# Dilated projections in half-bank passes, differential scores computed for two heads at once, and the PE, ACT and DVE order around them

A Trainium2 kernel in raw Bass, reviewed for correctness before it was run.

## The reference

~~~python
import math
import jax, jax.numpy as jnp
from jax import lax
import numpy as np
D_MODEL = 1024
BATCH = 1
SEQ = 256
DEPTH = 1
HEAD_DIM = 64
N_DIFF_HEADS = D_MODEL // HEAD_DIM // 2
DIFF_QK_DIM = HEAD_DIM // 2
N_DIL_HEADS = D_MODEL // HEAD_DIM // 2
N_HEADS_TOTAL = N_DIFF_HEADS + N_DIL_HEADS
MIX_WIDTH = N_HEADS_TOTAL * HEAD_DIM
DIL_PATTERNS = ((128, 1), (512, 4), (2048, 16))
Q_BLOCK = 128
N_EXPERTS = 32
TOP_K = 4
D_FF = D_MODEL
SWIGLU_LIMIT = 7.0
SWIGLU_ALPHA = 1.702
MOE_BLOCK = 256
NORM_EPS = 1e-5
DIFF_Q_COLS = N_DIFF_HEADS * 2 * DIFF_QK_DIM
DIFF_K_COLS = N_DIFF_HEADS * 2 * DIFF_QK_DIM
DIFF_V_COLS = N_DIFF_HEADS * HEAD_DIM
DIL_Q_COLS = N_DIL_HEADS * HEAD_DIM
DIL_K_COLS = N_DIL_HEADS * HEAD_DIM
DIL_V_COLS = N_DIL_HEADS * HEAD_DIM
IN_COLS = DIFF_Q_COLS + DIFF_K_COLS + DIFF_V_COLS + DIL_Q_COLS + DIL_K_COLS + DIL_V_COLS
kernel_name = "hybrid_diffattn_dilated_moe_block"
def rms_norm(x, w):
    xf = x.astype(jnp.float32)
    y = xf * lax.rsqrt(jnp.mean(xf * xf, axis=-1, keepdims=True) + NORM_EPS)
    return (y * w.astype(jnp.float32)).astype(x.dtype)
def alibi_slopes(n):
    return jnp.exp2(-8.0 * jnp.arange(1, n + 1, dtype=jnp.float32) / n)
def diff_attention(q, k, v, slopes, lam):
    S = q.shape[1]
    scale = DIFF_QK_DIM ** -0.5
    outs = []
    for i in range(S // Q_BLOCK):
        q0 = i * Q_BLOCK
        kend = q0 + Q_BLOCK
        qb, kb, vb = q[:, q0:kend], k[:, :kend], v[:, :kend]
        s = jnp.einsum('bqhmd,bkhmd->bhmqk', qb, kb,
                       preferred_element_type=jnp.float32) * scale
        dist = (q0 + jnp.arange(Q_BLOCK))[:, None] - jnp.arange(kend)[None, :]
        s = s - slopes[None, :, None, None, None] * dist.astype(jnp.float32)
        s = jnp.where(dist >= 0, s, -jnp.inf)
        p = jax.nn.softmax(s, axis=-1)
        pd = p[:, :, 0] - lam * p[:, :, 1]
        outs.append(jnp.einsum('bhqk,bkhd->bqhd', pd.astype(v.dtype), vb))
    return jnp.concatenate(outs, axis=1)
def dilated_pattern(q, k, v, slopes, window, dilation):
    B, S, H, Dh = q.shape
    L = S // dilation
    W = window // dilation
    nb = -(-L // W)
    Lp = nb * W
    N = B * dilation
    def to_sub(t):
        t = t.reshape(B, L, dilation, H, Dh).transpose(0, 2, 1, 3, 4).reshape(N, L, H, Dh)
        return jnp.pad(t, ((0, 0), (0, Lp - L), (0, 0), (0, 0)))
    qs, ks, vs = to_sub(q), to_sub(k), to_sub(v)
    qb = qs.reshape(N, nb, W, H, Dh)
    def kv_blocks(t):
        prev = jnp.pad(t, ((0, 0), (W, 0), (0, 0), (0, 0)))[:, :Lp].reshape(N, nb, W, H, Dh)
        cur = t.reshape(N, nb, W, H, Dh)
        return jnp.concatenate([prev, cur], axis=2)
    kb, vb = kv_blocks(ks), kv_blocks(vs)
    s = jnp.einsum('nbqhd,nbkhd->nbhqk', qb, kb,
                   preferred_element_type=jnp.float32) * (Dh ** -0.5)
    dist = jnp.arange(W)[:, None] - jnp.arange(2 * W)[None, :] + W
    kpos = (jnp.arange(nb) * W - W)[:, None] + jnp.arange(2 * W)[None, :]
    valid = ((dist >= 0) & (dist <= W))[None, :, :] & (kpos >= 0)[:, None, :]
    s = s - slopes[None, None, :, None, None] * (dist * dilation).astype(jnp.float32)
    s = jnp.where(valid[None, :, None, :, :], s, -jnp.inf)
    lse = jax.nn.logsumexp(s, axis=-1)
    p = jnp.exp(s - lse[..., None])
    o = jnp.einsum('nbhqk,nbkhd->nbqhd', p.astype(v.dtype), vb)
    o = o.reshape(N, Lp, H, Dh)[:, :L]
    o = o.reshape(B, dilation, L, H, Dh).transpose(0, 2, 1, 3, 4).reshape(B, S, H, Dh)
    lse = lse.transpose(0, 1, 3, 2).reshape(N, Lp, H)[:, :L]
    lse = lse.reshape(B, dilation, L, H).transpose(0, 2, 1, 3).reshape(B, S, H)
    return o, lse
def dilated_attention(q, k, v, slopes):
    outs, lses = [], []
    for window, dilation in DIL_PATTERNS:
        o, l = dilated_pattern(q, k, v, slopes, window, dilation)
        outs.append(o)
        lses.append(l)
    wts = jax.nn.softmax(jnp.stack(lses, axis=0), axis=0)
    o = jnp.sum(wts[..., None] * jnp.stack(outs, axis=0).astype(jnp.float32), axis=0)
    return o.astype(q.dtype)
def moe_ffn(h, router_w, router_b, w_gate_up, b_gate_up, w_down, b_down):
    Bb, S, D = h.shape
    T = Bb * S
    xf = h.reshape(T, D)
    logits = (xf @ router_w + router_b).astype(jnp.float32)
    top_v, top_i = lax.top_k(logits, TOP_K)
    gates = jax.nn.softmax(top_v, axis=-1)
    flat_e = top_i.reshape(-1)
    flat_t = jnp.arange(T * TOP_K, dtype=jnp.int32) // TOP_K
    flat_g = gates.reshape(-1)
    order = jnp.argsort(flat_e)
    se = flat_e[order]
    counts = jnp.bincount(flat_e, length=N_EXPERTS)
    starts = jnp.cumsum(counts) - counts
    pcounts = (counts + MOE_BLOCK - 1) // MOE_BLOCK * MOE_BLOCK
    pends = jnp.cumsum(pcounts)
    pstarts = pends - pcounts
    dest = pstarts[se] + jnp.arange(T * TOP_K) - starts[se]
    n_blocks = -(-(T * TOP_K + N_EXPERTS * (MOE_BLOCK - 1)) // MOE_BLOCK)
    R = n_blocks * MOE_BLOCK
    row_tok = jnp.full((R,), T, dtype=jnp.int32).at[dest].set(flat_t[order])
    row_gate = jnp.zeros((R,), dtype=h.dtype).at[dest].set(flat_g[order].astype(h.dtype))
    block_e = jnp.minimum(jnp.searchsorted(pends, jnp.arange(n_blocks) * MOE_BLOCK, side='right'),
                          N_EXPERTS - 1)
    x_pad = jnp.concatenate([xf, jnp.zeros((1, D), xf.dtype)], axis=0)
    def expert_block(args):
        tok, g, e = args
        xb = x_pad[tok]
        gu = xb @ w_gate_up[e] + b_gate_up[e]
        gate, up = gu[:, :D_FF], gu[:, D_FF:]
        gate = jnp.minimum(gate, SWIGLU_LIMIT)
        up = jnp.clip(up, -SWIGLU_LIMIT, SWIGLU_LIMIT)
        act = (up + 1.0) * (gate * jax.nn.sigmoid(SWIGLU_ALPHA * gate))
        return (act @ w_down[e] + b_down[e]) * g[:, None]
    out_rows = lax.map(expert_block, (row_tok.reshape(n_blocks, MOE_BLOCK),
                                      row_gate.reshape(n_blocks, MOE_BLOCK), block_e))
    y = jax.ops.segment_sum(out_rows.reshape(R, D), row_tok, num_segments=T + 1)[:T]
    return y.reshape(Bb, S, D)
def setup_inputs(seed: int = 0) -> dict:
    key = jax.random.key(seed)
    ks = jax.random.split(key, 18)
    f32 = jnp.float32
    nrm = lambda k, shape, scale: jax.random.normal(k, shape, f32) * scale
    return {
        "x": nrm(ks[0], (BATCH, SEQ, D_MODEL), 1.0),
        "attn_norm_w": 1.0 + nrm(ks[1], (DEPTH, D_MODEL), 0.02),
        "w_in": nrm(ks[2], (DEPTH, D_MODEL, IN_COLS), D_MODEL ** -0.5),
        "diff_lambda_q1": nrm(ks[3], (DEPTH, DIFF_QK_DIM), 0.1),
        "diff_lambda_k1": nrm(ks[4], (DEPTH, DIFF_QK_DIM), 0.1),
        "diff_lambda_q2": nrm(ks[5], (DEPTH, DIFF_QK_DIM), 0.1),
        "diff_lambda_k2": nrm(ks[6], (DEPTH, DIFF_QK_DIM), 0.1),
        "diff_subln_w": 1.0 + nrm(ks[7], (DEPTH, HEAD_DIM), 0.02),
        "w_out": nrm(ks[8], (DEPTH, MIX_WIDTH, D_MODEL), MIX_WIDTH ** -0.5),
        "ffn_norm_w": 1.0 + nrm(ks[9], (DEPTH, D_MODEL), 0.02),
        "router_w": nrm(ks[10], (DEPTH, D_MODEL, N_EXPERTS), D_MODEL ** -0.5),
        "router_b": nrm(ks[11], (DEPTH, N_EXPERTS), 0.01),
        "w_gate_up": nrm(ks[12], (DEPTH, N_EXPERTS, D_MODEL, 2 * D_FF), D_MODEL ** -0.5),
        "b_gate_up": nrm(ks[13], (DEPTH, N_EXPERTS, 2 * D_FF), 0.01),
        "w_down": nrm(ks[14], (DEPTH, N_EXPERTS, D_FF, D_MODEL), D_FF ** -0.5),
        "b_down": nrm(ks[15], (DEPTH, N_EXPERTS, D_MODEL), 0.01),
        "final_norm_w": 1.0 + nrm(ks[16], (D_MODEL,), 0.02),
    }
def reference(x, attn_norm_w, w_in, diff_lambda_q1, diff_lambda_k1, diff_lambda_q2,
              diff_lambda_k2, diff_subln_w, w_out, ffn_norm_w, router_w, router_b,
              w_gate_up, b_gate_up, w_down, b_down, final_norm_w):
    B, S, _ = x.shape
    slopes = alibi_slopes(N_HEADS_TOTAL)
    diff_slopes = slopes[0::2]
    dil_slopes = slopes[1::2]
    split_at = list(np.cumsum([DIFF_Q_COLS, DIFF_K_COLS, DIFF_V_COLS,
                               DIL_Q_COLS, DIL_K_COLS])[:])
    for l in range(DEPTH):
        h = rms_norm(x, attn_norm_w[l])
        proj = h @ w_in[l]
        dq, dk, dv, lq, lk, lv = jnp.split(proj, split_at, axis=-1)
        dq = dq.reshape(B, S, N_DIFF_HEADS, 2, DIFF_QK_DIM)
        dk = dk.reshape(B, S, N_DIFF_HEADS, 2, DIFF_QK_DIM)
        dv = dv.reshape(B, S, N_DIFF_HEADS, HEAD_DIM)
        lam_init = 0.8 - 0.6 * math.exp(-0.3 * l)
        lam = (jnp.exp(jnp.sum(diff_lambda_q1[l] * diff_lambda_k1[l]).astype(jnp.float32))
               - jnp.exp(jnp.sum(diff_lambda_q2[l] * diff_lambda_k2[l]).astype(jnp.float32))
               + lam_init)
        o_diff = diff_attention(dq, dk, dv, diff_slopes, lam)
        o_diff = rms_norm(o_diff, diff_subln_w[l]) * (1.0 - lam_init)
        lq = lq.reshape(B, S, N_DIL_HEADS, HEAD_DIM)
        lk = lk.reshape(B, S, N_DIL_HEADS, HEAD_DIM)
        lv = lv.reshape(B, S, N_DIL_HEADS, HEAD_DIM)
        o_dil = dilated_attention(lq, lk, lv, dil_slopes)
        mix = jnp.concatenate([o_diff.reshape(B, S, DIFF_V_COLS),
                               o_dil.reshape(B, S, DIL_V_COLS)], axis=-1)
        x = x + mix @ w_out[l]
        x = x + moe_ffn(rms_norm(x, ffn_norm_w[l]), router_w[l], router_b[l],
                        w_gate_up[l], b_gate_up[l], w_down[l], b_down[l])
    return rms_norm(x, final_norm_w)
_drawn_inputs = setup_inputs
def setup_inputs(seed=0):
    import zlib
    import numpy as np
    out = dict(_drawn_inputs(seed))
    spreads = {}
    factors = {'b_gate_up': 8.0, 'b_down': 8.0, 'final_norm_w': 2.858}
    for name, (base, spread) in spreads.items():
        noise = np.random.default_rng([zlib.crc32(name.encode()), seed]).standard_normal(out[name].shape)
        drawn = base * np.exp(spread * noise) if base else spread * noise
        out[name] = __import__('jax').numpy.asarray(drawn.astype(out[name].dtype))
    for name, factor in factors.items():
        out[name] = (out[name] * factor).astype(out[name].dtype)
    return out
~~~

## The kernel before

This version passed the check below.

Parts that the change does not touch are left out, as marked.

~~~python
import numpy as np
import concourse.bass as bass
from concourse import mybir
from concourse.alu_op_type import AluOpType as ALU
from contextlib import ExitStack
F32 = mybir.dt.float32
I32 = mybir.dt.int32
U32 = mybir.dt.uint32
BF16 = mybir.dt.bfloat16
ACT = mybir.ActivationFunctionType
AX = mybir.AxisListType
P = 128
T, D = 256, 1024
TT = T // P
KT = D // P
HD = 64
NH = 8
DK = HD // 2
EPS = 1e-5
LAM_INIT = 0.8 - 0.6
NE, TOPK, FF = 32, 4, 1024
LIMIT, ALPHA = 7.0, 1.702
CAP = 64
PAIRS = NE // 2
ROUNDS = T // CAP
SLOPES = [2.0 ** (-8.0 * (i + 1) / (2 * NH)) for i in range(2 * NH)]
FAR = 1e30
WS = 2048
GUN, DNN = 8, 2
FIRST = 3
SCRATCH = 256
EXTRA = 3
def moe_block(nc, x, attn_norm_w, w_in, lq1, lk1, lq2, lk2, subln_w, w_out, ffn_norm_w, router_w, router_b,
              w_gate_up, b_gate_up, w_down, b_down, final_norm_w, out):
    ctx = ExitStack()
    with ctx:
        def sb(name, shape, dt=F32):
            return ctx.enter_context(nc.sbuf_tensor(name, shape, dt))
        def sem(name):
            return ctx.enter_context(nc.semaphore(name))
# ... lines 41 to 62 left out
        NB = 2 * FF + D
# ... lines 64 to 81 left out
        ones = part(5120 + P // 2, P // 2).bitcast(BF16)
        lam_rows = part(2048, 4 * DK).rearrange("p (v d) -> p v d", v=4)
        prm_rows = part(3584, P)[0:16, :]
        dist_int = part(4352, 384).bitcast(I32)
# ... lines 86 to 107 left out
        psum = ctx.enter_context(nc.psum_tensor("psum", [P, 8, 512], F32))
# ... lines 109 to 115 left out
        w_in_first = [sem(f"w_in_first{i}") for i in range(2)]
        w_in_in = [sem(f"w_in_in{i}") for i in range(12)]
        w_out_in = [sem(f"w_out_in{i}") for i in range(4)]
        gu_in = [sem(f"gu_in{i}") for i in range(GUN)]
# ... lines 120 to 138 left out
        rs_ready = sem("rs_ready")
        consts = sem("consts")
        h_ready = sem("h_ready")
        prmT_done = sem("prmT_done")
        prm_ready = sem("prm_ready")
        bias_split = sem("bias_split")
        hT_done = sem("hT_done")
        hT_ready_v = sem("hT_ready_v")
        hT_ready_a = sem("hT_ready_a")
        diag_ready = sem("diag_ready")
        rs_row_done = sem("rs_row_done")
        ones_made = sem("ones_made")
        dqk_used = sem("dqk_used")
        dv_done = sem("dv_done")
        eq_used = sem("eq_used")
        ek_done = sem("ek_done")
        ev_used = sem("ev_used")
        qk_ready = sem("qk_ready")
        v_ready = sem("v_ready")
        lam_sum = sem("lam_sum")
        lam_exp = sem("lam_exp")
        scores_done = sem("scores_done")
        scores_read = sem("scores_read")
        max_ready = sem("max_ready")
        exp_done = sem("exp_done")
        probs_ready = sem("probs_ready")
        sums_ready = sem("sums_ready")
        probsT_done = sem("probsT_done")
        probsT_ready = sem("probsT_ready")
        pv_done = sem("pv_done")
        pv_read = sem("pv_read")
# ... lines 170 to 194 left out
        sig_ready = sem("sig_ready")
        act_ready = sem("act_ready")
        bias_sel_ready = sem("bias_sel_ready")
        selT_done = sem("selT_done")
        combT_ready = sem("combT_ready")
        actT_done = sem("actT_done")
        actT_ready = sem("actT_ready")
        yrow_ready = sem("yrow_ready")
        dve_loop = sem("dve_loop")
        bias_used = sem("bias_used")
        sig_top = sem("sig_top")
        acc_done = sem("acc_done")
        tok = "b (a p) d -> p (b a) d"
        TURN_AT = {4: 0, 6: 1, 8: 2, 10: 3}
        PAIR_AT = {11: 4, 13: 5, 15: 6}
        DQK, DV, EQ, EK, EV = range(5)
        FILL = {0: [(DV, k) for k in range(4, KT)], 1: [(EQ, 2), (EQ, 3)], 2: [(EQ, 4), (EQ, 5), (EQ, 6)],
                3: [(EQ, 7), (EK, 0), (EK, 1)], 4: [(EK, 2), (EK, 3), (EK, 4)], 5: [(EK, 5), (EK, 6), (EK, 7)],
                6: [(EV, 0), (EV, 1)], 7: [(EV, 2), (EV, 3), (EV, 4)], 8: [(EV, 5), (EV, 6), (EV, 7)]}
        OUT = {9: [(0, 1), (0, 0)], 10: [(1, 0)], 11: [(2, 0)], 12: [(3, 0)], 13: [(1, 1)], 14: [(4, 0)], 15: [(5, 0)]}
        block = ctx.enter_context(nc.Block())
        @block.sync
        def _(sp):
            xv = x.rearrange(tok, p=P)
            for a in range(TT):
                sp.dma_start(xres[:, a, :], xv[:, a, :]).then_inc(x_in[a], 16)
            w_in_v = w_in.rearrange("o (k p) c -> p (o k) c", p=P)
            for k in range(2):
                sp.dma_start(gu_ring[:, 0, D * k:D * (k + 1)], w_in_v[:, k, 0:D]).then_inc(w_in_first[k], 16)
            for g in range(3):
                if g == 1:
                    for q in range(3):
                        rows = bias_rows[NE * q:NE * (q + 1), :]
                        sp.dma_start(rows[:, 0:2 * FF], b_gate_up[0, :, :]).then_inc(bias_in, 16)
                        sp.dma_start(rows[:, 2 * FF:NB], b_down[0, :, :]).then_inc(bias_in, 16)
                    for i, v in enumerate((lq1, lk1, lq2, lk2)):
                        sp.dma_start(lam_rows[:, i, :], v.broadcast_to([P, DK])).then_inc(small_in, 16)
                    sp.dma_start(rb[:, :], router_b.broadcast_to([P, NE])).then_inc(small_in, 16)
                for q in range(g == 0, 4):
                    s = 4 * g + q
                    sp.dma_start(gu_ring[:, s, :].rearrange("p (k c) -> p k c", k=2),
                                 w_in_v[:, 2 * q:2 * q + 2, D * g:D * (g + 1)]).then_inc(w_in_in[s], 16)
            w_out_v = w_out.rearrange("o (k p) c -> p (o k) c", p=P)
            gu_v = w_gate_up[0, :, :, :].rearrange("e (q p j) c -> p e q (j c)", p=P, j=2)
# ... lines 239 to 241 left out
            def load_gu(e, half, q):
                s = 4 * half + q
                w = gu_v[:, e, q, :] if e < 4 else gu_v4[:, e, q // 2, 2 * WS * (q % 2):2 * WS * (q % 2 + 1)]
                sp.dma_start(gu_ring[:, 2 * s:2 * s + 2, :].rearrange("p j c -> p (j c)"), w).then_inc(gu_in[s], 16)
            def load_wide(e, half, q):
                r = GUN * half + 4 * q
                sp.dma_start(gu_ring[:, r:r + 4, :].rearrange("p (e j) c -> p e (j c)", e=1),
                             gu_v4[:, bass.ds(e, 1), q, :]).then_inc(gu_wide[2 * half + q], 16)
            def load_dn(e, half, q):
# ... lines 251 to 253 left out
            for s in range(GUN):
                if s == 2:
                    load_dn(1, 1, 0)
                    sp.wait_ge(bias_split, 1)
                    for q in range(4):
                        sp.dma_start(dn_ring[:, q, :].rearrange("p (k c) -> p k c", k=2),
                                     w_out_v[:, 2 * q:2 * q + 2, :]).then_inc(w_out_in[q], 16)
                if s < 6:
                    sp.wait_ge((dqk_used, eq_used, ev_used)[s // 2], 2 * (s % 2) + 2)
                elif s == 6:
                    sp.wait_ge(ev_used, 4)
                    sp.wait_ge(scores_done, NH)
                else:
                    sp.wait_ge(scores_done, 2 * NH)
                    sp.wait_ge(pv_done, NH)
                    sp.wait_ge(mixT_done, NH)
# ... lines 270 to 286 left out
            def gu_part(e, k, value):
                sp.wait_ge(gu_used, value)
                sp.dma_start(gu_ring[:, k, :], gu_v[:, e, k // 2, WS * (k % 2):WS * (k % 2 + 1)]).then_inc(gu_in[k // 2], 16)
            for k in range(6):
                gu_part(2, k, k + 1)
# ... lines 292 to 333 left out
            sp.wait_ge(gu_used, j * GUN - 1 + EXTRA)
            sp.dma_start(gu_ring[:, 12, :], last4[:, 0, :]).then_inc(gu_tail[0], 16)
            sp.dma_start(gu_ring[:, 13, :], last4[:, 1, :]).then_inc(gu_tail[1], 16)
            sp.wait_ge(gu_used, j * GUN + EXTRA)
            sp.dma_start(gu_ring[:, 14, :], last4[:, 2, :]).then_inc(gu_tail[2], 16)
            sp.dma_start(gu_ring[:, 15, 0:FF], last4[:, 3, 0:FF]).then_inc(gu_tail[3], 16)
            sp.dma_start(gu_ring[:, 15, FF:WS], last4[:, 3, FF:WS]).then_inc(gu_tail[4], 16)
            sp.wait_ge(dn_used, j * (2 * DNN))
            sp.dma_start(dn_odd[:, 0, :], dn_v[:, NE - 1, 0, 0:WS]).then_inc(dn_tail[0], 16)
# ... lines 343 to 355 left out
        def _(pool):
# ... lines 357 to 395 left out
            link(nc.gpsimd.memset(ones, 1.0))
            nc.gpsimd.affine_select(out=tri, in_=ones, compare_op=ALU.is_gt, fill=0.0, base=0,
                                    pattern=[[1, P]], channel_multiplier=-1).then_inc(tri_made, 1)
            for a in range(TT):
# ... lines 400 to 403 left out
        def _(act):
# ... lines 405 to 411 left out
            for b, turned in ((0, KT + 2), (2, KT + 6)):
# ... lines 413 to 418 left out
                for k in (2 * b, 2 * b + 1):
                    nc.scalar.activation(hT[:, k, :], bank[4 + b][:, T * (k % 2):T * (k % 2 + 1)], ACT.Copy,
                                         scale=prm[:, k:k + 1]).then_inc(hT_ready_a, 1)
            act.wait_ge(lam_sum, 1)
            nc.scalar.activation(st[:, 6:8], st[:, 4:6], ACT.Exp).then_inc(lam_exp, 1)
            for i in range(2):
                act.dma_start(prm[HD * i:HD * (i + 1), 16:17], subln_w.rearrange("o d -> d o")).then_inc(sub_in, 16)
            def keep_v(done, n, b0, c0):
                act.wait_ge(done, n)
                act.wait_ge(rs_ready, 1)
                for a in range(TT):
                    last = nc.scalar.activation(vS[:, a, c0:c0 + 512], bank[b0 + a][:, :], ACT.Copy,
                                                scale=st[:, 2 + a:3 + a])
                last.then_inc(v_ready, 1)
            def exps(g):
                act.wait_ge(max_ready, g + 1)
                s = scores[g % 2]
                lo, z = 24 + 4 * (g % 2), 32 + 4 * (g % 2)
                maps = 2 if g < NH else 1
                for c, w, i in ((0, T, 2), (T, P, 0)):
                    for m in range(maps):
                        acc = {"accum_out": st[:, z + i + m:z + i + m + 1]} if g < NH else {}
                        last = nc.scalar.activation(s[:, m, c:c + w], s[:, m, c:c + w], ACT.Exp,
                                                    bias=st[:, lo + i + m:lo + i + m + 1], scale=-1.0, **acc)
                last.then_inc(exp_done, 1)
            def turn_probs(g):
                act.wait_ge(probsT_done, g + 1)
                if g >= NH + 2:
                    act.wait_ge(mixT_done, (g - NH) // 2 + 4)
                elif g >= 1:
                    act.wait_ge(pv_done, min(g, NH))
                nc.scalar.activation(probsT[g % 2 if g >= NH else 0], bank[6][:, 0:384], ACT.Copy).then_inc(probsT_ready, 1)
            def keep_pv(g):
                act.wait_ge(pv_done, g + 1)
                nc.scalar.activation(hmix[:, :, HD * g:HD * (g + 1)],
                                     bank[7][:, 0:P].rearrange("p (a d) -> p a d", a=TT), ACT.Copy).then_inc(pv_read, 1)
            def keep_mixT(kt):
                act.wait_ge(mixT_done, kt + 1)
                if kt == 0:
                    act.wait_ge(sub_ready, 1)
                scale = prm[:, 16:17] if kt < NH // 2 else 1.0
                nc.scalar.activation(mixT[:, kt, :], bank[7][:, P:P + T], ACT.Copy, scale=scale)\
                    .then_inc(mixT_ready, 1)
            exps(0)
            for g in range(2 * NH + 1):
                if g == NH + 1:
                    keep_v(ev_used, 4, 0, 512)
                if g >= 1:
                    turn_probs(g - 1)
                if g in PAIR_AT:
                    keep_mixT(PAIR_AT[g])
                if g in TURN_AT and g > NH:
                    keep_mixT(TURN_AT[g])
                if g + 1 < 2 * NH:
                    exps(g + 1)
                if g == 0:
                    keep_v(dv_done, 1, 6, 0)
                if g in TURN_AT and g <= NH:
                    keep_mixT(TURN_AT[g])
                if 1 <= g <= NH:
                    keep_pv(g - 1)
                if g == NH:
                    act.wait_ge(scores_read, NH)
                    act.dma_start(rw, router_w.rearrange("o (k p) e -> p (o k) e", p=P)).then_inc(rw_in, 16)
                    act.dma_start(ffn_p[:, :].rearrange("p (q j) -> p q j", j=2),
                                  ffn_norm_w.rearrange("o (q p j) -> p (o q) j", p=P, j=2)).then_inc(ffn_in, 16)
            keep_mixT(NH - 1)
            for a in range(TT):
                if a == 1:
                    act.wait_ge(x1T_done, KT + 4)
                    nc.scalar.activation(x1T[1][:, 0:4, :].rearrange("p k t -> p (k t)"), bank[6][:, :], ACT.Copy)\
                        .then_inc(x1T_ready_a, 1)
                act.wait_ge(x1_ready, 2 * a + 2)
                squares(a).then_inc(sq_done, 1)
# ... lines 493 to 512 left out
            def expert(j, half, last=False):
                def nth(m, c):
                    return j * (2 * m) + (m * half + c)
                if last:
                    act.wait_ge(gate_done, 1)
                else:
                    act.wait_ge(gu_used, nth(4, 4) + EXTRA)
                nc.scalar.activation(sig_t, bank[2][:, :], ACT.Sigmoid, scale=ALPHA).then_inc(sig_ready, 1)
                keep_actT(nth(1, 1))
                if last:
                    keep_comb(nth(1, 1), 2)
                    keep_y(nth(DNN, DNN))
                else:
                    keep_y(nth(DNN, DNN))
                    keep_comb(nth(1, 1))
# ... lines 528 to 558 left out
                act.wait_ge(h_ready, 2 * a + 2)
                act.dma_start(out_v[:, a, 512:D], hmix[:, a, 512:D]).then_inc(out_done, 16)
        @block.tensor
        def _(pe):
            mm = nc.tensor.matmul
            def turn(dst, src, rows=P):
                return nc.tensor.transpose(dst, src, ident[0:rows, 0:rows])
            pe.wait_ge(filler_made, 1)
            for i in range(7):
                mm(bank[1][:, 0:P], posm[:, 0, 0:P], posm[:, 0, 0:P], start=True, stop=True)
            pe.wait_ge(tables, 1)
            def turn_x(a, k):
                c = T * (k % 2) + P * a
                turn(bank[4 + k // 2][:, c:c + P], xres[:, a, P * k:P * (k + 1)]).then_inc(hT_done, 1)
            def project(chunk, k):
                g = (0, 1, 1, 2, 2)[chunk]
                s = 4 * g + k // 2
                base = D * (k % 2)
                w = gu_ring[:, s, base:base + D]
                if s == 0:
                    pe.wait_ge(w_in_first[k], 16)
                elif chunk in (DQK, DV, EK) and k % 2 == 0:
                    pe.wait_ge(w_in_in[s], 16)
                if chunk in (DQK, EQ, EK):
                    b0, m0, n = {DQK: (0, 0, 8), EQ: (0, 4, 4), EK: (2, 0, 4)}[chunk]
                    for m in range(n):
                        b, c = b0 + m // 2, T * (m % 2)
                        last = mm(bank[b][:, c:c + T], w[:, P * (m0 + m):P * (m0 + m + 1)], hT[:, k, :],
                                  start=(k == 0 and m % 2 == 0), stop=(k == KT - 1), skip_group_check=True)
                else:
                    b0, v0 = {DV: (6, 0), EV: (0, 512)}[chunk]
                    for a in range(TT):
                        last = mm(bank[b0 + a][:, :], hT[:, k, P * a:P * (a + 1)], w[:, v0:v0 + 512],
                                  start=(k == 0), stop=(k == KT - 1))
                if chunk in (DQK, EQ, EV) and k % 2:
                    last.then_inc({DQK: dqk_used, EQ: eq_used, EV: ev_used}[chunk], 1)
                if chunk == DV and k == KT - 1:
                    last.then_inc(dv_done, 1)
                if chunk == EK and k == KT - 1:
                    last.then_inc(ek_done, 1)
            pe.wait_ge(x_in[0], 16)
            for k in range(KT):
                turn_x(0, k)
            pe.wait_ge(prm_in, 16 * 2)
            turn(bank[0][:, 0:16], prm_rows, 16).then_inc(prmT_done, 1)
            pe.wait_ge(x_in[1], 16)
            for k in range(4):
                turn_x(1, k)
            for k in range(KT):
                if k == 2:
                    for kk in range(4, KT):
                        turn_x(1, kk)
                if k == 6:
                    pe.wait_ge(ones_made, 1)
                    pe.wait_ge(diag_ready, 1)
                    for a in range(TT):
                        last = mm(bank[4][:, P * a:P * (a + 1)], ones_f, diag[:, a, :], start=True, stop=True)
                    last.then_inc(rs_row_done, 1)
                if k in (0, 1, 4, 5):
                    pe.wait_ge(hT_ready_a, (1, 2, 0, 0, 3, 4)[k])
                elif k % 2 == 0:
                    pe.wait_ge(hT_ready_v, (0, 0, 1, 0, 0, 0, 2)[k])
                project(DQK, k)
            def score(g):
                if g in (0, 4):
                    pe.wait_ge(qk_ready, {0: 2, 4: 4}[g])
                if g >= 1:
                    pe.wait_ge(scores_read, g)
                h = g % NH
                for m in range(2):
                    r0 = HD * (h % 2) + DK * m
                    q, k = qkT[r0:r0 + DK, h // 2, :], qkT[r0:r0 + DK, 4 + h // 2, :]
                    mm(bank[4 + m][:, 0:T], q[:, P:T], k, start=True, stop=True)
                    last = mm(bank[4 + m][:, T:T + P], q[:, 0:P], k[:, 0:P], start=True, stop=True)
                last.then_inc(scores_done, 1)
            def score_pair(g):
                if g == NH:
                    pe.wait_ge(qk_ready, 8)
                pe.wait_ge(scores_read, g)
                heads = [(qkT[HD * m:HD * (m + 1), 4 + g // 2, :], qkT[HD * m:HD * (m + 1), 8 + g // 2, :]) for m in range(2)]
                for m, (q, k) in enumerate(heads):
                    mm(bank[4 + m][:, 0:T], q[:, P:T], k, start=True, stop=True)
                for m, (q, k) in enumerate(heads):
                    mm(bank[4 + m][:, T:T + P], q[:, 0:P], k[:, 0:P], start=True, stop=True).then_inc(scores_done, 1)
            def turn_probs(g):
                pe.wait_ge(probs_ready, g + 1)
                if g == 0:
                    pe.wait_ge(v_ready, 1)
                if g >= 1:
                    pe.wait_ge(probsT_ready, g)
                for b, c in enumerate((0, 1, 2) if g < NH else (1, 2, 0)):
                    last = turn(bank[6][:, P * c:P * (c + 1)], probs[g % 2][:, P * b:P * (b + 1)])
                last.then_inc(probsT_done, 1)
            def pv(g):
                pe.wait_ge(probsT_ready, g + 1)
                if g >= 1:
                    pe.wait_ge(pv_read, g)
                turned = sum(at <= g + 1 for at in TURN_AT)
                if turned:
                    pe.wait_ge(mixT_ready, turned)
                pt = probsT[0]
                v = vS[:, :, HD * g:HD * (g + 1)]
                mm(bank[7][:, 0:HD], pt[:, T:T + P], v[:, 0, :], start=True, stop=True)
                mm(bank[7][:, HD:P], pt[:, 0:P], v[:, 0, :], start=True, stop=False)
                mm(bank[7][:, HD:P], pt[:, P:T], v[:, 1, :], start=False, stop=True).then_inc(pv_done, 1)
            def pv_pair(g):
                if g == NH:
# ... lines 666 to 669 left out
                for b in range(2):
                    for m in range(2):
                        last = mm(bank[7][HD * m:HD * (m + 1), P + P * b:P + T], vS[:, b, HD * (g + m):HD * (g + m + 1)],
                                  probsT[m][:, T * b:T + P * b], start=(b == 0), stop=(b == 1), skip_group_check=True)
                last.then_inc(mixT_done, 1)
            def turn_mix(kt, g):
# ... lines 676 to 682 left out
            def out_half(kt, a, c):
                pe.wait_ge(mixT_ready, kt + 1)
                if kt == 0 and a == 1:
                    pe.wait_ge(qk_ready, 8)
                if kt == 0 and a == 0:
                    pe.wait_ge(v_ready, 2)
                pe.wait_ge(w_out_in[kt // 2], 16)
                w0 = D * (kt % 2) + 512 * c
                last = mm(bank[2 * a + c][:, :], mixT[:, kt, P * a:P * (a + 1)], dn_ring[:, kt // 2, w0:w0 + 512],
                          start=(kt == 0), stop=(kt == KT - 1))
                if c == 1 and (kt < KT // 2 or (kt == 5 and a == 1)):
                    last.then_inc(w_out_used, 1)
                if kt == KT - 1:
                    last.then_inc(x1_done, 1)
            def out_project(kt, a):
                for c in range(2):
                    out_half(kt, a, c)
            project(DV, 0)
            project(DV, 1)
            score(0)
            project(DV, 2)
            project(DV, 3)
            for g in range(2 * NH):
                if g == 1:
                    pe.wait_ge(qk_ready, 3)
                    project(EQ, 0)
                    project(EQ, 1)
                if g >= 1:
                    turn_probs(g - 1)
                if g + 1 < NH:
                    score(g + 1)
                elif g % 2 and g + 1 < 2 * NH:
                    score_pair(g + 1)
                for i, (chunk, k) in enumerate(FILL.get(g, ())):
                    if k == 0:
                        pe.wait_ge(qk_ready, {EK: 4, EV: 6}[chunk])
                    project(chunk, k)
                    if i == 0 and g in TURN_AT:
                        turn_mix(TURN_AT[g], g)
                if g in TURN_AT and g > NH:
                    turn_mix(TURN_AT[g], g)
                for kt, a in OUT.get(g, ()):
                    out_project(kt, a)
                if 1 <= g <= NH:
                    pv(g - 1)
                elif g >= NH + 2 and g % 2 == 0:
                    pv_pair(g - 2)
            def turn_x1(a, k):
                pe.wait_ge(x1_ready, 2 * a + 1 + k // 4)
                b, c = ((4 + k // 4, P * (k % 4)) if a == 0 else (6, P * k) if k < 4 else (7, P * (k - 4)) if k < 6
                        else (5, P * (k - 6)))
                turn(bank[b][:, c:c + P], xres[:, a, P * k:P * (k + 1)]).then_inc(x1T_done, 1)
            def router_logits(a):
                for k in range(KT):
                    if k == 0:
                        pe.wait_ge(x1T_ready_a, a + 1)
                        pe.wait_ge(rw_ready, 1)
                    elif k == 4:
                        pe.wait_ge(x1T_ready_v, a + 1)
                    elif k == 6 and a == 1:
                        pe.wait_ge(x1T_ready_v, 3)
                    c = NE * (k // 2)
                    last = mm(bank[2 * a][c:c + NE, 0:P], rw[:, k, :], x1T[a][:, k, :], start=(k % 2 == 0),
                              stop=(k % 2 == 1), skip_group_check=True)
                last.then_inc(logitsT_done, 1)
            def turn_logits(a):
                pe.wait_ge(logitsT_ready, a + 1)
                turn(bank[2 * a + 1][:, 0:P], logitsT[:, P * a:P * (a + 1)]).then_inc(logits_done, 1)
            def begin_sum(a, c):
                return mm(bank[(0, 5)[a] + c][:, :], ident[:, :], xres[:, a, 512 * c:512 * (c + 1)], start=True,
                          stop=True, skip_group_check=True)
            def count_before(dst, parts):
                for i, (m, a) in enumerate(parts):
                    for k in range(TOPK):
                        last = mm(dst, m, sel_k[:, a, k, :], start=(i == 0 and k == 0),
                                  stop=(i == len(parts) - 1 and k == TOPK - 1))
                return last
            out_project(6, 0)
# ... lines 761 to 822 left out
            def add_bias(b, c, col, half):
                return mm(bank[b][CAP * c:CAP * (c + 1), :], bias_sel[half][0:3 * NE, :], bias3[0:3 * NE, col:col + 512],
                          start=True, stop=False, skip_group_check=True)
            def gate_up_bias(v, half, gathered=None, b0=2):
                pe.wait_ge(bias_sel_ready, v)
                for b in range(2):
                    if gathered is not None:
                        pe.wait_ge(xg_ready, gathered * 2 + (b + 1))
                    for c in range(2):
                        add_bias(b0 + b, c, FF * b + 512 * c, half)
            def times_gate_up(k, b, half, b0):
                for c in range(2):
                    w0 = FF * b + 512 * c
# ... lines 836 to 848 left out
            def parts_more(s):
                return 16 * (s < 3)
            def gate_up(j, half, tail=False, ks=range(KT), b0=2, wide=True, late=0):
                for k in ks:
                    s = 4 * half + k // 2
# ... lines 854 to 994 left out
        def _(dve):
            V = nc.vector
# ... lines 997 to 1012 left out
            for b, turned in ((1, KT + 4), (3, KT + 8)):
                dve.wait_ge(hT_done, turned)
                V.tensor_tensor(hT[:, 2 * b:2 * b + 2, :], bank[4 + b][:, :].rearrange("p (k t) -> p k t", k=2),
                                prm[:, 2 * b:2 * b + 2].unsqueeze(2).broadcast_to([P, 2, T]), ALU.mult)\
                    .then_inc(hT_ready_v, 1)
# ... lines 1018 to 1031 left out
            link(V.tensor_tensor(dist_diff, dist_diff, scores[1][:, 0, :], ALU.max))
            def keep_qk(t0, b, scale):
                V.scalar_tensor_tensor(out=qkT[:, t0:t0 + 2, :], in0=bank[b][:, :].rearrange("p (m t) -> p m t", m=2),
                                       scalar=scale, in1=rs_row.unsqueeze(1).broadcast_to([P, 2, T]), op0=ALU.mult,
                                       op1=ALU.mult).then_inc(qk_ready, 1)
            def rest_of_bias(n):
                rows = slice(NE * (2 - n), 2 * NE)
                link(V.tensor_tensor(bias_rest[rows, :], (bias_rows if n == 2 else bias_rest)[rows, :], bias3[rows, :],
                                     ALU.subtract))
            def bias_part(n):
                rows = slice(NE * (2 - n), 2 * NE)
                return V.tensor_copy(bias3[rows, :], bias_rest[rows, :])
            dve.wait_ge(bias_in, 16 * 6)
            link(V.tensor_scalar(bias_rows[0:3 * NE, FF:2 * FF], bias_rows[0:3 * NE, FF:2 * FF], 1.0, None, ALU.add))
            link(V.tensor_copy(bias3[0:3 * NE, :], bias_rows[0:3 * NE, :]))
            rest_of_bias(2)
            link(bias_part(2))
            dve.wait_ge(small_in, 16 * 5)
            for i in range(2):
                ins = V.tensor_tensor_reduce(out=lam_rows[:, 2 * i, :], in0=lam_rows[:, 2 * i, :],
                                             in1=lam_rows[:, 2 * i + 1, :], scale=1.0, scalar=0.0,
                                             op0=ALU.mult, op1=ALU.add, accum_out=st[:, 4 + i:5 + i])
                if i == 0:
                    link(ins)
            ins.then_inc(lam_sum, 1)
            def negated_scores(g):
                dve.wait_ge(scores_done, g + 1)
                slope = SLOPES[2 * (g % NH) + (g >= NH)]
                dist = dist_diff if g < NH else dist_dil
                maps, b = (2, 4) if g < NH else (1, 4 + g % 2)
                s = scores[g % 2]
                V.scalar_tensor_tensor(out=s[:, 0:maps, :], in0=dist.unsqueeze(1).broadcast_to([P, maps, T + P]),
                                       scalar=slope, in1=psum[:, b:b + maps, 0:T + P], op0=ALU.mult,
                                       op1=ALU.subtract).then_inc(scores_read, 1)
                dve.wait_ge(scores_read, g + 1)
                for c, w, i in ((0, T, 2), (T, P, 0)):
                    lo = 24 + 4 * (g % 2) + i
                    ins = V.tensor_reduce(st[:, lo:lo + maps], s[:, 0:maps, c:c + w], AX.X, ALU.min)
                ins.then_inc(max_ready, 1)
            def diff_probs(g):
                dve.wait_ge(exp_done, g + 1)
                s, pr = scores[g % 2], probs[g % 2]
                link(V.reciprocal(st[:, 56:60], st[:, 32 + 4 * (g % 2):36 + 4 * (g % 2)]))
                link(V.tensor_scalar(st[:, 57:60:2], st[:, 57:60:2], st[:, 8:9], None, ALU.mult))
                for c, w, z in ((0, T, 58), (T, P, 56)):
# ... lines 1077 to 1093 left out
            def norm_pair(kt):
# ... lines 1095 to 1098 left out
                link(V.tensor_reduce(st[:, 12:16].rearrange("p (a h) -> p a h", a=TT),
                                     sq.rearrange("p a (h d) -> p a h d", d=HD), AX.X, ALU.add))
                V.tensor_scalar(st[:, 16:20], st[:, 12:16], 1.0 / HD, EPS, ALU.mult, ALU.add).then_inc(ms_ready, 1)
                dve.wait_ge(rs_ready, 2 + kt)
                hv4 = hv.rearrange("p a (h d) -> p a h d", d=HD)
                rs = st[:, 20:24].rearrange("p (a h) -> p a h", a=TT).unsqueeze(3).broadcast_to([P, TT, 2, HD])
                V.tensor_tensor(hv4, hv4, rs, ALU.mult).then_inc(mix_ready, 1)
            dve.wait_ge(rs_row_done, 1)
            link(V.tensor_copy(rs_row, bank[4][:, 0:T]))
            dve.wait_ge(dqk_used, 4)
            for h in range(2):
                keep_qk(2 * h, h, DK ** -0.5)
                keep_qk(4 + 2 * h, 2 + h, 1.0)
            negated_scores(0)
            dve.wait_ge(lam_exp, 1)
            link(V.tensor_tensor(st[:, 8:9], st[:, 6:7], st[:, 7:8], ALU.subtract))
            link(V.tensor_scalar(st[:, 8:9], st[:, 8:9], LAM_INIT, None, ALU.add))
            for g in range(2 * NH):
                if g < NH:
                    negated_scores(g + 1)
                    diff_probs(g)
                else:
                    dil_probs(g)
                    if g + 1 < 2 * NH:
                        negated_scores(g + 1)
                if g == 1:
                    rest_of_bias(1)
                if g == 2:
                    bias_part(1).then_inc(bias_split, 1)
                    dve.wait_ge(sub_in, 16 * 2)
                    V.tensor_scalar(prm[:, 16:17], prm[:, 16:17], 1.0 - LAM_INIT, None, ALU.mult).then_inc(sub_ready, 1)
                if g == NH - 2:
                    dve.wait_ge(ek_done, 1)
                    for h in range(2):
                        keep_qk(12 + 2 * h, 2 + h, 1.0)
                if g >= 3 and g % 2 == 1 and g <= NH + 1:
                    norm_pair((g - 3) // 2)
                if g == 4:
                    dve.wait_ge(eq_used, 4)
                    for h in range(2):
                        keep_qk(8 + 2 * h, h, HD ** -0.5)
            dve.wait_ge(rw_in, 16)
            V.tensor_tensor(rw, rw, prm[:, 8:16].unsqueeze(2).broadcast_to([P, KT, NE]), ALU.mult).then_inc(rw_ready, 1)
            link(V.tensor_copy(iota_e, iota[:, 0:NE]))
            link(V.tensor_scalar(iota_1, iota[:, :], 1.0, None, ALU.add))
            link(V.memset(posm[:, :, :], -1.0))
            link(V.tensor_reduce(expert_of[:, 0:NE], ident[:, 0:3 * NE].rearrange("p (q e) -> p e q", q=3), AX.X, ALU.add))
            link(V.tensor_copy(expert_of[:, NE:NE + 1], expert_of[:, 0:1]))
            def choose_bias(e, half):
                V.tensor_copy(bias_sel[half][0:3 * NE, :],
                              expert_of[0:3 * NE, bass.ds(e, 1)].broadcast_to([3 * NE, CAP])).then_inc(bias_sel_ready, 1)
            choose_bias(0, 0)
            def add_x1(a):
                for c in range(2):
                    dve.wait_ge(x1_done, 2 * a + c + 1)
                    xs = xres[:, a, 512 * c:512 * (c + 1)]
# ... lines 1155 to 1252 left out
            STEPS = 7
            def next_sel(j, chain):
# ... lines 1255 to 1257 left out
                V.tensor_tensor(flat, flat, st[:, 2:4].unsqueeze(2).broadcast_to([P, TT, P]), ALU.mult)\
                    .then_inc(sel_ready, 1)
            def activate(n, chain, b0=2, sig=sig_t):
                chain(V.tensor_scalar(up_t, bank[b0 + 1][:, :], 1.0 - LIMIT, 1.0 + LIMIT, ALU.max, ALU.min))
                dve.wait_ge(sig_ready, n)
# ... lines 1263 to 1327 left out
_INS = ['x', 'attn_norm_w', 'w_in', 'diff_lambda_q1', 'diff_lambda_k1', 'diff_lambda_q2', 'diff_lambda_k2',
        'diff_subln_w', 'w_out', 'ffn_norm_w', 'router_w', 'router_b', 'w_gate_up', 'b_gate_up', 'w_down', 'b_down',
        'final_norm_w']
def kernel(**inputs):
# ... lines 1332 to 1335 left out
    for name in _INS:
        a = np.ascontiguousarray(inputs[name])
        arrays[f"in_{name}_dram"] = a
        args.append(nc.dram_tensor(f"in_{name}_dram", a.shape, mybir.dt.from_np(a.dtype), kind="ExternalInput").ap())
    out = nc.dram_tensor("out_0_dram", (1, T, D), F32, kind="ExternalOutput").ap()
# ... lines 1341 to 1344 left out
~~~

## The change

The differential scores of two neighbouring heads are issued together as K=32 matmuls on row groups 0, 32, 64 and 96, each row group with its own bank, so the small matmuls can overlap in the PE array. Even heads keep banks 4 and 5, and odd heads take banks 2 and 3. To free those banks, the dilated Q, K and V projections run as six half passes through banks 0 and 1 only, spread over heads 1 to 8 by `HALVES` and `FILLED`. DVE evacuates each Q and K half when it is ready, the bias split moves to head 0, and ACT takes the turned mix before the next exponentials.

~~~diff
--- before.py
+++ after.py
@@ -150,9 +150,9 @@
         ones_made = sem("ones_made")
         dqk_used = sem("dqk_used")
         dv_done = sem("dv_done")
         eq_used = sem("eq_used")
-        ek_done = sem("ek_done")
+        half_done = sem("half_done")
         ev_used = sem("ev_used")
         qk_ready = sem("qk_ready")
         v_ready = sem("v_ready")
         lam_sum = sem("lam_sum")
@@ -206,12 +206,12 @@
         acc_done = sem("acc_done")
         tok = "b (a p) d -> p (b a) d"
         TURN_AT = {4: 0, 6: 1, 8: 2, 10: 3}
         PAIR_AT = {11: 4, 13: 5, 15: 6}
-        DQK, DV, EQ, EK, EV = range(5)
-        FILL = {0: [(DV, k) for k in range(4, KT)], 1: [(EQ, 2), (EQ, 3)], 2: [(EQ, 4), (EQ, 5), (EQ, 6)],
-                3: [(EQ, 7), (EK, 0), (EK, 1)], 4: [(EK, 2), (EK, 3), (EK, 4)], 5: [(EK, 5), (EK, 6), (EK, 7)],
-                6: [(EV, 0), (EV, 1)], 7: [(EV, 2), (EV, 3), (EV, 4)], 8: [(EV, 5), (EV, 6), (EV, 7)]}
+        DQK, DV = range(2)
+        EQ, EK, EV = range(3)
+        HALVES = [(c, h, k) for c in (EQ, EK, EV) for h in range(2) for k in range(KT)]
+        FILLED = (0, 0, 8, 14, 20, 26, 32, 36, 42, 48)
         OUT = {9: [(0, 1), (0, 0)], 10: [(1, 0)], 11: [(2, 0)], 12: [(3, 0)], 13: [(1, 1)], 14: [(4, 0)], 15: [(5, 0)]}
         block = ctx.enter_context(nc.Block())
         @block.sync
         def _(sp):
@@ -466,16 +466,14 @@
                 if g >= 1:
                     turn_probs(g - 1)
                 if g in PAIR_AT:
                     keep_mixT(PAIR_AT[g])
-                if g in TURN_AT and g > NH:
+                if g in TURN_AT:
                     keep_mixT(TURN_AT[g])
                 if g + 1 < 2 * NH:
                     exps(g + 1)
                 if g == 0:
                     keep_v(dv_done, 1, 6, 0)
-                if g in TURN_AT and g <= NH:
-                    keep_mixT(TURN_AT[g])
                 if 1 <= g <= NH:
                     keep_pv(g - 1)
                 if g == NH:
                     act.wait_ge(scores_read, NH)
@@ -570,33 +568,47 @@
             def turn_x(a, k):
                 c = T * (k % 2) + P * a
                 turn(bank[4 + k // 2][:, c:c + P], xres[:, a, P * k:P * (k + 1)]).then_inc(hT_done, 1)
             def project(chunk, k):
-                g = (0, 1, 1, 2, 2)[chunk]
-                s = 4 * g + k // 2
+                s = 4 * chunk + k // 2
                 base = D * (k % 2)
                 w = gu_ring[:, s, base:base + D]
                 if s == 0:
                     pe.wait_ge(w_in_first[k], 16)
-                elif chunk in (DQK, DV, EK) and k % 2 == 0:
+                elif k % 2 == 0:
                     pe.wait_ge(w_in_in[s], 16)
-                if chunk in (DQK, EQ, EK):
-                    b0, m0, n = {DQK: (0, 0, 8), EQ: (0, 4, 4), EK: (2, 0, 4)}[chunk]
-                    for m in range(n):
-                        b, c = b0 + m // 2, T * (m % 2)
-                        last = mm(bank[b][:, c:c + T], w[:, P * (m0 + m):P * (m0 + m + 1)], hT[:, k, :],
+                if chunk == DQK:
+                    for m in range(KT):
+                        b, c = m // 2, T * (m % 2)
+                        last = mm(bank[b][:, c:c + T], w[:, P * m:P * (m + 1)], hT[:, k, :],
                                   start=(k == 0 and m % 2 == 0), stop=(k == KT - 1), skip_group_check=True)
+                    if k % 2:
+                        last.then_inc(dqk_used, 1)
                 else:
-                    b0, v0 = {DV: (6, 0), EV: (0, 512)}[chunk]
                     for a in range(TT):
-                        last = mm(bank[b0 + a][:, :], hT[:, k, P * a:P * (a + 1)], w[:, v0:v0 + 512],
-                                  start=(k == 0), stop=(k == KT - 1))
-                if chunk in (DQK, EQ, EV) and k % 2:
-                    last.then_inc({DQK: dqk_used, EQ: eq_used, EV: ev_used}[chunk], 1)
-                if chunk == DV and k == KT - 1:
-                    last.then_inc(dv_done, 1)
-                if chunk == EK and k == KT - 1:
-                    last.then_inc(ek_done, 1)
+                        last = mm(bank[6 + a][:, :], hT[:, k, P * a:P * (a + 1)], w[:, 0:512], start=(k == 0),
+                                  stop=(k == KT - 1))
+                    if k == KT - 1:
+                        last.then_inc(dv_done, 1)
+            def project_half(chunk, h, k):
+                g = (1, 2, 2)[chunk]
+                w = gu_ring[:, 4 * g + k // 2, D * (k % 2):D * (k % 2) + D]
+                if chunk == EK and h == 0 and k % 2 == 0:
+                    pe.wait_ge(w_in_in[4 * g + k // 2], 16)
+                if k == 0:
+                    pe.wait_ge(qk_ready, ((1, 3), (5, 6), (7, 8))[chunk][h])
+                if chunk == EV:
+                    last = mm(bank[h][:, :], hT[:, k, P * h:P * (h + 1)], w[:, 512:D], start=(k == 0), stop=(k == KT - 1))
+                else:
+                    for m in range(2):
+                        c = (512, 0)[chunk] + P * (2 * h + m)
+                        last = mm(bank[h][:, T * m:T * (m + 1)], w[:, c:c + P], hT[:, k, :], start=(k == 0 and m == 0),
+                                  stop=(k == KT - 1), skip_group_check=True)
+                if h == 1 and chunk != EK:
+                    if k % 2:
+                        last.then_inc({EQ: eq_used, EV: ev_used}[chunk], 1)
+                elif k == KT - 1:
+                    last.then_inc(half_done, 1)
             pe.wait_ge(x_in[0], 16)
             for k in range(KT):
                 turn_x(0, k)
             pe.wait_ge(prm_in, 16 * 2)
@@ -618,20 +630,21 @@
                     pe.wait_ge(hT_ready_a, (1, 2, 0, 0, 3, 4)[k])
                 elif k % 2 == 0:
                     pe.wait_ge(hT_ready_v, (0, 0, 1, 0, 0, 0, 2)[k])
                 project(DQK, k)
-            def score(g):
-                if g in (0, 4):
-                    pe.wait_ge(qk_ready, {0: 2, 4: 4}[g])
-                if g >= 1:
+            def score_maps(g):
+                if g == 0:
+                    pe.wait_ge(qk_ready, 4)
+                else:
                     pe.wait_ge(scores_read, g)
-                h = g % NH
-                for m in range(2):
-                    r0 = HD * (h % 2) + DK * m
-                    q, k = qkT[r0:r0 + DK, h // 2, :], qkT[r0:r0 + DK, 4 + h // 2, :]
-                    mm(bank[4 + m][:, 0:T], q[:, P:T], k, start=True, stop=True)
-                    last = mm(bank[4 + m][:, T:T + P], q[:, 0:P], k[:, 0:P], start=True, stop=True)
-                last.then_inc(scores_done, 1)
+                maps = [(bank[(4, 2)[i] + m], HD * i + DK * m) for i in range(2) for m in range(2)]
+                q, k = qkT[:, g // 2, :], qkT[:, 4 + g // 2, :]
+                for b, r in maps:
+                    mm(b[:, 0:T], q[r:r + DK, P:T], k[r:r + DK, :], start=True, stop=True)
+                for i, (b, r) in enumerate(maps):
+                    last = mm(b[:, T:T + P], q[r:r + DK, 0:P], k[r:r + DK, 0:P], start=True, stop=True)
+                    if i % 2:
+                        last.then_inc(scores_done, 1)
             def score_pair(g):
                 if g == NH:
                     pe.wait_ge(qk_ready, 8)
                 pe.wait_ge(scores_read, g)
@@ -698,27 +711,26 @@
                 for c in range(2):
                     out_half(kt, a, c)
             project(DV, 0)
             project(DV, 1)
-            score(0)
-            project(DV, 2)
-            project(DV, 3)
+            score_maps(0)
+            for k in range(2, KT):
+                project(DV, k)
             for g in range(2 * NH):
+                fill = HALVES[FILLED[g]:FILLED[g + 1]] if g <= NH else []
                 if g == 1:
-                    pe.wait_ge(qk_ready, 3)
-                    project(EQ, 0)
-                    project(EQ, 1)
+                    for chunk, h, k in fill[0:4]:
+                        project_half(chunk, h, k)
+                    fill = fill[4:]
                 if g >= 1:
                     turn_probs(g - 1)
-                if g + 1 < NH:
-                    score(g + 1)
+                if g % 2 and g + 1 < NH:
+                    score_maps(g + 1)
                 elif g % 2 and g + 1 < 2 * NH:
                     score_pair(g + 1)
-                for i, (chunk, k) in enumerate(FILL.get(g, ())):
-                    if k == 0:
-                        pe.wait_ge(qk_ready, {EK: 4, EV: 6}[chunk])
-                    project(chunk, k)
-                    if i == 0 and g in TURN_AT:
+                for i, (chunk, h, k) in enumerate(fill):
+                    project_half(chunk, h, k)
+                    if i == 1 and g in TURN_AT:
                         turn_mix(TURN_AT[g], g)
                 if g in TURN_AT and g > NH:
                     turn_mix(TURN_AT[g], g)
                 for kt, a in OUT.get(g, ()):
@@ -1057,9 +1069,9 @@
             def negated_scores(g):
                 dve.wait_ge(scores_done, g + 1)
                 slope = SLOPES[2 * (g % NH) + (g >= NH)]
                 dist = dist_diff if g < NH else dist_dil
-                maps, b = (2, 4) if g < NH else (1, 4 + g % 2)
+                maps, b = (2, 4 - 2 * (g % 2)) if g < NH else (1, 4 + g % 2)
                 s = scores[g % 2]
                 V.scalar_tensor_tensor(out=s[:, 0:maps, :], in0=dist.unsqueeze(1).broadcast_to([P, maps, T + P]),
                                        scalar=slope, in1=psum[:, b:b + maps, 0:T + P], op0=ALU.mult,
                                        op1=ALU.subtract).then_inc(scores_read, 1)
@@ -1120,24 +1132,23 @@
                 else:
                     dil_probs(g)
                     if g + 1 < 2 * NH:
                         negated_scores(g + 1)
-                if g == 1:
+                if g == 0:
                     rest_of_bias(1)
+                    bias_part(1).then_inc(bias_split, 1)
                 if g == 2:
-                    bias_part(1).then_inc(bias_split, 1)
                     dve.wait_ge(sub_in, 16 * 2)
                     V.tensor_scalar(prm[:, 16:17], prm[:, 16:17], 1.0 - LAM_INIT, None, ALU.mult).then_inc(sub_ready, 1)
-                if g == NH - 2:
-                    dve.wait_ge(ek_done, 1)
-                    for h in range(2):
-                        keep_qk(12 + 2 * h, 2 + h, 1.0)
+                if g in (2, 3, 4, 6):
+                    h = (2, 3, 4, 6).index(g)
+                    if h == 1:
+                        dve.wait_ge(eq_used, 4)
+                    else:
+                        dve.wait_ge(half_done, (1, 0, 2, 3)[h])
+                    keep_qk(8 + 2 * h, h % 2, HD ** -0.5 if h < 2 else 1.0)
                 if g >= 3 and g % 2 == 1 and g <= NH + 1:
                     norm_pair((g - 3) // 2)
-                if g == 4:
-                    dve.wait_ge(eq_used, 4)
-                    for h in range(2):
-                        keep_qk(8 + 2 * h, h, HD ** -0.5)
             dve.wait_ge(rw_in, 16)
             V.tensor_tensor(rw, rw, prm[:, 8:16].unsqueeze(2).broadcast_to([P, KT, NE]), ALU.mult).then_inc(rw_ready, 1)
             link(V.tensor_copy(iota_e, iota[:, 0:NE]))
             link(V.tensor_scalar(iota_1, iota[:, :], 1.0, None, ALU.add))
~~~

## The check

The check is the build for the chip, then a run in the instruction-level simulator with its race detector on. The run must end, and the outputs must be finite and agree with the reference within bounds. The ways it can end:

A. it passes
B. a data race: two accesses to the same memory (SBUF, PSUM or DRAM) that nothing orders, a PSUM bank conflict among them
C. a semaphore race: a wait that different increments can meet, or an increment or clear that is not ordered with a wait and can change what the wait sees
D. deadlock or hang: instructions wait on each other for ever, whether the build finds the cycle, the simulator stops, or the run times out
E. NaN or inf turns up in an output or on the way
F. wrong values: finite, but they differ from the reference by more than the check allows
G. a read of memory that was never written or still holds another tile's data, or an access out of bounds
H. the build refuses the kernel: no space, an operand or instruction that the hardware rules do not allow, or a check of the builder such as low-precision accumulation
I. the chip stops the program with an error

## The review, before the run

**Banks 0 and 1.** Six halves alternate between the two banks. `project_half` waits `qk_ready` at `((1, 3), (5, 6), (7, 8))[chunk][h]`.
- DVE's first four evacuations go bank 0, 2, 1, 3, so counts 1 and 3 free banks 0 and 1.
- The later ones are `keep_qk(8 + 2 * h, h % 2, ...)`, giving 5 (bank 0), 6 (bank 1), 7 (bank 0) and 8 (bank 1). Each wait names the evacuation of the bank about to be overwritten.
- EV is read by `keep_v(ev_used, 4, 0, 512)`, and `out_half(0, 0, ...)` waits `v_ready` 2.

**Banks 2 and 3.** This place looked most doubtful.
- `score_maps(0)` waits `qk_ready` 4, so DQK has left all four banks. Later pairs wait `scores_read >= g`, so both earlier heads are read.
- `out_half(0, 1, ...)` still waits only `qk_ready` 8, which is no longer raised by an evacuation of these banks. Their last reader is `negated_scores(7)`. PE has already passed `scores_read >= 8` in `score_pair(8)` at g=7, before the output projection at g=9. Safe.
- DVE reads `4 - 2 * (g % 2)`, which matches `(4, 2)[i]`.

**Counts.**
- `scores_done` rises twice per pair, at i=1 and i=3, so 8 after four pairs.
- `half_done` rises for EQ h0, EK h0, EK h1 and EV h0. The waits are 1, 2 and 3; the fourth goes unused.
- `eq_used` and `ev_used` rise four times each, only in the h=1 pass. SP's refills of ring slots 4–7 and 8–11 therefore follow both passes and DV. `ev_used` 4 is also the last use of `hT`.

**Deadlock.** `FILLED` puts EQ h0 in g=1, the end of EQ h1 in g=3, the end of EK h0 in g=4, the end of EK h1 in g=5, and EV in g=6 to 8.
- DVE's waits at g=2, 3, 4 and 6 need PE work of g=1, 3, 4 and 5.
- PE needs `qk_ready` 5 in g=3, 6 in g=4, 7 in g=6 and 8 in g=7, given by DVE in g=2, 3, 4 and 6. Each side precedes the other's need.
- In g=3, `score_maps(4)` and EQ k=6, 7 come before the EK wait, so DVE's `eq_used` wait is met.

**ACT order.** `keep_mixT` now precedes `exps(g + 1)` at g=4, 6 and 8. It needs `turn_mix` of the same g, which needs `norm_pair` at DVE g-1. That needs at most `exp_done` g, from `exps(g - 1)` in ACT's trip g-2. No cycle. `pv` still waits `mixT_ready`, so bank 7 stays ordered. `turn_mix` fires once per entry: i==1 exists for fills of length 6, 4 and 6, and g=10 uses the other branch.

**Implied ordering on `probs`.** Scores once followed `turn_probs` every trip; now only on odd trips. DVE at g=6 writes `probs[0]`, last read by `turn_probs(4)`. It has waited `scores_done` 8, issued after that turn at PE g=5. Trips 2 and 4 hold the same way.

**Shapes and flags.**
- EQ columns start at 512, EK at 0, EV at 512, as in the weight layout.
- `start=(k == 0 and m == 0)` clears the bank's written-bits, so m=1 overwrites its own columns. The PSUM page of the Trainium skill describes this bank-wide clear.
- The four row groups write four different banks.
- The `w_in_in` waits for groups 1 and 2 are done by DV and EK h0.

**Bias split.** `rest_of_bias(1)` is linked, so `bias_part(1)` reads finished data. `bias_split` now releases `dn_ring` to `w_out` earlier.

**Least trust.** Scratch aliasing lies in lines not shown: what else shares `dn_ring` before g=2, and what shares `qkT` tiles 8 to 13, now written at g=2 to 4. Of the visible aliases, `lam_rows` is consumed by DVE before the loop and `prm_rows` by PE before DQK, and `dist_int` appears to feed only the distance tables.

Arithmetic is unchanged, so values should match the earlier version.

A 88%, B 5%, C 1%, D 2%, E 0.5%, F 1.5%, G 1%, H 1%, I 0%

Forecast: A.

## The result

The version failed with a data race.

~~~text
RaceCondition: Single-core race (core 0)
WRITE(mixed) without proper synchronization with prior op READ(mixed) which is DVE instruction #58, but this WRITE is only synchronized with DVE instructions through #57.
Prior Instruction I-2810 : DVE TensorScalarPtr wait:S[dve_step]>=28 out=[dt.float32@mixed_set+10368:[[13568, 128], [1, 128]]] in=[dt.float32@mixed_set+9216:[[13568, 128], [1, 128]], dt.float32@st_set+56:[[64, 128], [1, 1]], dt.float32@mixed_set+9600:[[13568, 128], [1, 128]]] op0=AluOpType.mult reverse0=False op1=AluOpType.subtract reverse1=False apply_transpose=False is_tensor_scalar_addr=False is_scalar_tensor_tensor=True is_tensor_tensor_scan=False negate_second_output=False  update:S[probs_ready]++1
Current Instruction I-2812 : DVE TensorScalarPtr wait:S[scores_done]>=4 out=[dt.float32@mixed_set+8960:[[13568, 128], [1, 768]]] in=[dt.float32@mixed_set+10880:[[13568, 128], [0, 2], [1, 384]], 0.08838834764831845, dt.float32@psum_set+1024:[[4096, 128], [512, 2], [1, 384]]] op0=AluOpType.mult reverse0=False op1=AluOpType.subtract reverse1=False apply_transpose=False is_tensor_scalar_addr=False is_scalar_tensor_tensor=True is_tensor_tensor_scan=False negate_second_output=False  update:S[scores_read]++1
~~~

## The repair

A later version passed the same check. Against the failing version:

~~~diff
--- before.py
+++ after.py
@@ -1130,18 +1130,20 @@
                     negated_scores(g + 1)
                     diff_probs(g)
                 else:
                     dil_probs(g)
                     if g + 1 < 2 * NH:
                         negated_scores(g + 1)
                 if g == 0:
                     rest_of_bias(1)
                     bias_part(1).then_inc(bias_split, 1)
+                if g == 1:
+                    dve.wait_ge(probs_ready, g + 1)
                 if g == 2:
                     dve.wait_ge(sub_in, 16 * 2)
                     V.tensor_scalar(prm[:, 16:17], prm[:, 16:17], 1.0 - LAM_INIT, None, ALU.mult).then_inc(sub_ready, 1)
                 if g in (2, 3, 4, 6):
                     h = (2, 3, 4, 6).index(g)
                     if h == 1:
                         dve.wait_ge(eq_used, 4)
                     else:
                         dve.wait_ge(half_done, (1, 0, 2, 3)[h])
~~~

## Why

The fault is a write-after-read on `scores[1]` between two DVE instructions of neighbouring loop trips.

**Reading the message.**
- The current instruction waits `scores_done>=4` and reads PSUM at 1024, which is bank 2. In `negated_scores(g)` the wait is `g + 1`, so this is head 3. DVE issues it at the top of trip g=2 through `negated_scores(g + 1)`. It writes 768 columns from 8960, which is the whole of `scores[1]`.
- The prior instruction reads 9216 and 9600, that is 8960+256 and 8960+384+256: columns `T` to `T + P` of maps 0 and 1. It takes its scalar from `st` column 56 and raises `probs_ready`. That is the last pass of `diff_probs(1)`, issued in trip g=1.
- Head 3 reuses the buffer of head 1, and nothing makes DVE wait for that last read.

**What used to order it.** The earlier kernel had two edges.
- PE ran `turn_probs(g - 1)` and then `score(g + 1)` in each of trips 1 to 6. In PE trip 2, `turn_probs(1)` waited `probs_ready` 2 before `score(3)` raised `scores_done` to 4. DVE's wait for 4 therefore implied that `diff_probs(1)` had ended.
- At g=1, `rest_of_bias(1)` followed `diff_probs(1)` and was linked. The body of `link` is left out, but the printed `dve_step` wait shows a DVE step counter. Waiting for a later instruction of an in-order engine would also cover #58.

**What the change removed.**
- `score_maps(2)` runs in PE trip 1, after `turn_probs(0)` only, and raises `scores_done` to both 3 and 4. The value 4 now proves only `probs_ready` 1.
- The bias split moved to `if g == 0:`, so nothing in trip 1 follows `diff_probs(1)`. The last wait on DVE's own steps is the `dve_step` wait carried by that read itself, which fits "through #57".

**Why only this trip.**
- Even heads are covered. `negated_scores(2)`, `(4)` and `(6)` wait for values that PE raises after `turn_probs(0)`, `(2)` and `(4)`.
- Heads 5 and 7 have the same gap on the PE side. However, `norm_pair(0)` and `norm_pair(1)` run at the end of trips 3 and 5, with a linked `tensor_reduce` and the wait `dve.wait_ge(rs_ready, 2 + kt)`.
- Head 1 has no earlier head in its buffer.
- The repaired version passes with a wait at g=1 alone, which agrees with this count.

**The repair.** The added `dve.wait_ge(probs_ready, g + 1)` under `if g == 1:` makes DVE wait for 2, the increment that the last instruction of `diff_probs(1)` makes on completion. The next DVE work is `negated_scores(3)`. This is a real ordering on the reader itself, so it cures the race rather than hiding it. The repair has no other lines.

The half-bank passes, `FILLED`, `half_done`, the bank choice `4 - 2 * (g % 2)` and the ACT reorder play no part in the reported race. They passed unchanged in the later version.

**Not settled.** It was not run whether putting the linked `rest_of_bias(1)` back at g=1 would alone satisfy the checker. Nor was the paired scores change run with the old bias position. By reading, both would keep an edge. I-2811 is not printed.

## On a chip

Harm on a chip is not shown. The Trainium skill's VectorE page says that a next op that is not held starts before the pipe has emptied, but the wrong data it reports between two DVE ops comes from stale reads after writes. It gives no measurement of a later write overtaking an earlier read as here, so only the checker is known to object.

## The review in hindsight

The review had the right clue: "Scores once followed `turn_probs` every trip; now only on odd trips." It then asked only what that lost edge meant for `probs`, and closed with "Trips 2 and 4 hold the same way." That is true for `probs`, which PE reads. It never asked the same of `scores[g % 2]`, which `diff_probs` reads and `negated_scores` overwrites two heads later.

The step was one sum away. `scores_done` 4 comes from `score_maps(2)` in PE trip 1, behind `turn_probs(0)`, so it implies `probs_ready` 1, while head 3 needs 2.

The second miss was "`rest_of_bias(1)` is linked, so `bias_part(1)` reads finished data." That checked the new place and not what leaving g=1 took away. With the block gone, the only DVE wait between the last read of `diff_probs(1)` and the write of `negated_scores(3)` is that for `scores_done` 4. All of this but the end of `diff_probs` and the body of `link` is in printed lines, and the scratch aliasing, given as the least trusted place, was not needed.

## What to carry to other kernels

When a producer is batched so that one step raises a semaphore for two items, recompute what each value proves. The later item's value may no longer stand behind the work that used to come between the two. Do this for every double buffer that leaned on the value, including one that a single engine such as DVE both reads and overwrites, because the checker wants that order shown by a wait or an explicit drain. When a linked instruction is moved, check the place it left as well as the place it went to.
